# Start-up of the attention kernel: one-pass gain broadcast, split first weight load, and a reordered first Q block

A Trainium2 kernel in raw Bass, reviewed for correctness before it was run.

## The reference

~~~python
import jax, jax.numpy as jnp
from jax import lax
import numpy as np
D_MODEL = 1024
BATCH = 1
SEQ = 512
DEPTH = 1
SGU_WIDTH = D_MODEL
SGU_GROUPS = 8
SGU_GROUP_DIM = SGU_WIDTH // SGU_GROUPS
CHUNK = 128
HEAD_DIM = 64
N_Q_HEADS = D_MODEL // HEAD_DIM
N_KV_HEADS = N_Q_HEADS // 4
Q_PER_KV = N_Q_HEADS // N_KV_HEADS
WINDOW = 128
BLOCK = 128
ROPE_DIM = HEAD_DIM // 4
ROPE_THETA = 500000.0
ATTN_WIDTH = N_Q_HEADS * HEAD_DIM
KV_WIDTH = N_KV_HEADS * HEAD_DIM
D_FF = 4 * D_MODEL
EPS = 1e-6
IN_SPLITS = (SGU_WIDTH, SGU_WIDTH, ATTN_WIDTH, KV_WIDTH, KV_WIDTH, D_MODEL, D_MODEL)
IN_WIDTH = sum(IN_SPLITS)
kernel_name = "hybrid_gated_sgu_swa_sink_block"
def rms_norm(x, g):
    xf = x.astype(jnp.float32)
    y = xf * lax.rsqrt(jnp.mean(xf * xf, axis=-1, keepdims=True) + EPS)
    return (y * g.astype(jnp.float32)).astype(x.dtype)
def layer_norm(x, g, b):
    xf = x.astype(jnp.float32)
    mu = jnp.mean(xf, axis=-1, keepdims=True)
    var = jnp.mean(jnp.square(xf - mu), axis=-1, keepdims=True)
    y = (xf - mu) * lax.rsqrt(var + EPS)
    return (y * g.astype(jnp.float32) + b.astype(jnp.float32)).astype(x.dtype)
def partial_rotary(x, positions):
    inv_freq = ROPE_THETA ** (-jnp.arange(0, ROPE_DIM, 2, dtype=jnp.float32) / ROPE_DIM)
    ang = positions.astype(jnp.float32)[..., None] * inv_freq
    cos = jnp.cos(ang)[:, :, None, :]
    sin = jnp.sin(ang)[:, :, None, :]
    xr = x[..., :ROPE_DIM].astype(jnp.float32)
    x1, x2 = xr[..., : ROPE_DIM // 2], xr[..., ROPE_DIM // 2:]
    rot = jnp.concatenate([x1 * cos - x2 * sin, x2 * cos + x1 * sin], axis=-1).astype(x.dtype)
    return jnp.concatenate([rot, x[..., ROPE_DIM:]], axis=-1)
def chunked_spatial_gating(u, v, ln_g, ln_b, w_s, b_s):
    B, S, _ = v.shape
    n_chunks = S // CHUNK
    vn = layer_norm(v, ln_g, ln_b)
    vc = vn.reshape(B, n_chunks, CHUNK, SGU_GROUPS, SGU_GROUP_DIM)
    causal = jnp.tril(jnp.ones((CHUNK, CHUNK), dtype=bool))
    w = jnp.where(causal[None], w_s, jnp.zeros_like(w_s))
    mixed = jnp.einsum('gts,bcsge->bctge', w, vc) + b_s.T[None, None, :, :, None]
    return u * mixed.reshape(B, S, SGU_WIDTH)
def sliding_window_sink_attention(q, k, v, sinks):
    B, S = q.shape[0], q.shape[1]
    n_blocks = S // BLOCK
    qb = q.reshape(B, n_blocks, BLOCK, N_KV_HEADS, Q_PER_KV, HEAD_DIM)
    kb = k.reshape(B, n_blocks, BLOCK, N_KV_HEADS, HEAD_DIM)
    vb = v.reshape(B, n_blocks, BLOCK, N_KV_HEADS, HEAD_DIM)
    pad = ((0, 0), (1, 0), (0, 0), (0, 0), (0, 0))
    k_band = jnp.concatenate([jnp.pad(kb, pad)[:, :-1], kb], axis=2)
    v_band = jnp.concatenate([jnp.pad(vb, pad)[:, :-1], vb], axis=2)
    scores = jnp.einsum('bnqgrd,bnkgd->bngrqk', qb, k_band).astype(jnp.float32) * (HEAD_DIM ** -0.5)
    blk = jnp.arange(n_blocks)[:, None]
    qpos = blk * BLOCK + jnp.arange(BLOCK)[None, :]
    kpos = (blk - 1) * BLOCK + jnp.arange(2 * BLOCK)[None, :]
    diff = qpos[:, :, None] - kpos[:, None, :]
    allowed = (diff >= 0) & (diff < WINDOW) & (kpos[:, None, :] >= 0)
    scores = jnp.where(allowed[None, :, None, None], scores, jnp.float32(-1e30))
    sink = sinks.astype(jnp.float32).reshape(N_KV_HEADS, Q_PER_KV)[None, None, :, :, None, None]
    m = jnp.maximum(jnp.max(scores, axis=-1, keepdims=True), sink)
    p = jnp.exp(scores - m)
    denom = jnp.sum(p, axis=-1, keepdims=True) + jnp.exp(sink - m)
    p = (p / denom).astype(v.dtype)
    out = jnp.einsum('bngrqk,bnkgd->bnqgrd', p, v_band)
    return out.reshape(B, S, ATTN_WIDTH)
def hybrid_layer(x, positions, w_in, ln_v_gain, ln_v_bias, w_spatial, b_spatial, sinks,
                 w_a, w_b, w_o, norm_mix_pre, norm_mix_post,
                 w_ff_in, w_ff_out, norm_ff_pre, norm_ff_post):
    B, S, _ = x.shape
    h = rms_norm(x, norm_mix_pre)
    proj = h @ w_in
    offs = np.cumsum(IN_SPLITS)[:-1].tolist()
    u, v_sgu, q, k, v_att, gate_a, gate_b = jnp.split(proj, offs, axis=-1)
    a = chunked_spatial_gating(jax.nn.gelu(u), jax.nn.gelu(v_sgu), ln_v_gain, ln_v_bias, w_spatial, b_spatial)
    q = partial_rotary(q.reshape(B, S, N_Q_HEADS, HEAD_DIM), positions)
    k = partial_rotary(k.reshape(B, S, N_KV_HEADS, HEAD_DIM), positions)
    v_att = v_att.reshape(B, S, N_KV_HEADS, HEAD_DIM)
    att = sliding_window_sink_attention(q, k, v_att, sinks)
    merged = jax.nn.sigmoid(gate_a) * (a @ w_a) + jax.nn.sigmoid(gate_b) * (att @ w_b)
    x = x + rms_norm(merged @ w_o, norm_mix_post)
    hf = rms_norm(x, norm_ff_pre)
    ff = jnp.square(jax.nn.relu(hf @ w_ff_in)) @ w_ff_out
    return x + rms_norm(ff, norm_ff_post)
def setup_inputs(seed: int = 0) -> dict:
    key = jax.random.key(seed)
    ks = jax.random.split(key, 20)
    f32 = jnp.float32
    def nrm(k, shape, scale):
        return jax.random.normal(k, shape, dtype=f32) * scale
    def gain(k, shape):
        return 1.0 + 0.05 * jax.random.normal(k, shape, dtype=f32)
    x = jax.random.normal(ks[0], (BATCH, SEQ, D_MODEL), dtype=f32)
    offset = jax.random.randint(ks[1], (BATCH, 1), 0, 4096, dtype=jnp.int32)
    positions = offset + jnp.arange(SEQ, dtype=jnp.int32)[None, :]
    return {
        "x": x,
        "positions": positions,
        "w_in": nrm(ks[2], (DEPTH, D_MODEL, IN_WIDTH), D_MODEL ** -0.5),
        "ln_v_gain": gain(ks[3], (DEPTH, SGU_WIDTH)),
        "ln_v_bias": nrm(ks[4], (DEPTH, SGU_WIDTH), 0.02),
        "w_spatial": nrm(ks[5], (DEPTH, SGU_GROUPS, CHUNK, CHUNK), CHUNK ** -0.5),
        "b_spatial": gain(ks[6], (DEPTH, SGU_GROUPS, CHUNK)),
        "sinks": nrm(ks[7], (DEPTH, N_Q_HEADS), 0.5),
        "w_a": nrm(ks[8], (DEPTH, SGU_WIDTH, D_MODEL), SGU_WIDTH ** -0.5),
        "w_b": nrm(ks[9], (DEPTH, ATTN_WIDTH, D_MODEL), ATTN_WIDTH ** -0.5),
        "w_o": nrm(ks[10], (DEPTH, D_MODEL, D_MODEL), D_MODEL ** -0.5),
        "norm_mix_pre": gain(ks[11], (DEPTH, D_MODEL)),
        "norm_mix_post": gain(ks[12], (DEPTH, D_MODEL)),
        "w_ff_in": nrm(ks[13], (DEPTH, D_MODEL, D_FF), D_MODEL ** -0.5),
        "w_ff_out": nrm(ks[14], (DEPTH, D_FF, D_MODEL), D_FF ** -0.5),
        "norm_ff_pre": gain(ks[15], (DEPTH, D_MODEL)),
        "norm_ff_post": gain(ks[16], (DEPTH, D_MODEL)),
    }
def reference(x, positions, w_in, ln_v_gain, ln_v_bias, w_spatial, b_spatial, sinks,
              w_a, w_b, w_o, norm_mix_pre, norm_mix_post,
              w_ff_in, w_ff_out, norm_ff_pre, norm_ff_post):
    for l in range(DEPTH):
        x = hybrid_layer(x, positions, w_in[l], ln_v_gain[l], ln_v_bias[l], w_spatial[l], b_spatial[l],
                         sinks[l], w_a[l], w_b[l], w_o[l], norm_mix_pre[l], norm_mix_post[l],
                         w_ff_in[l], w_ff_out[l], norm_ff_pre[l], norm_ff_post[l])
    return x
_drawn_inputs = setup_inputs
def setup_inputs(seed=0):
    import zlib
    import numpy as np
    out = dict(_drawn_inputs(seed))
    spreads = {}
    factors = {'ln_v_gain': 2.96, 'ln_v_bias': 7.304, 'sinks': 8.0}
    for name, (base, spread) in spreads.items():
        noise = np.random.default_rng([zlib.crc32(name.encode()), seed]).standard_normal(out[name].shape)
        drawn = base * np.exp(spread * noise) if base else spread * noise
        out[name] = __import__('jax').numpy.asarray(drawn.astype(out[name].dtype))
    for name, factor in factors.items():
        out[name] = (out[name] * factor).astype(out[name].dtype)
    return out
~~~

## The kernel before

This version passed the check below.

Parts that the change does not touch are left out, as marked.

~~~python
import itertools
from contextlib import ExitStack
import numpy as np
import concourse.bass as bass
from concourse import mybir
F32 = mybir.dt.float32
F32R = mybir.dt.float32r
I32 = mybir.dt.int32
ACT = mybir.ActivationFunctionType
ALU = mybir.AluOpType
P = 128
D = 1024
S = 512
TT = S // P
KT = D // P
HD = 64
NQ = D // HD
NKV = NQ // 4
QPK = NQ // NKV
NH = NQ + NKV
ROT = HD // 4 // 2
GROUPS = 8
FF = 4 * D
IN_W = 3 * D + 2 * NKV * HD + 2 * D
EPS = 1e-6
SCRATCH = 2048
ROOT_MEAN = D ** -0.5
STEP_B = 28
NEG = -1e30
WARM_FIRST = 9
WARM_UP = 12
G_ROWS = 4
G_COLS = D // G_ROWS
SLOTS = 4
UNIT = KT * P
COL = 512
C_U, C_V, C_Q = 0, D, 2 * D
C_KV = C_Q + D
C_GATES = C_KV + 2 * NKV * HD
U_QKV = 0
U_SIDE = U_QKV + 12
SIDE = 3 * KT
U_VSGU = U_SIDE + SIDE
U_WB = U_VSGU + 8
U_WA = U_WB + 8
U_WO = U_WA + 8
U_FF = U_WO + 8
CHUNKS = 4
FF_UNITS = FF // P // CHUNKS
PAIRS = FF_UNITS // 2
PRODUCTS = ["P1", "P5", "P6", "P7", "P4", "P3", "P2"]
ITEMS = FF_UNITS + 2 * len(PRODUCTS)
UNITS = U_FF + CHUNKS * ITEMS
LAST_TWO = [(CHUNKS - 1, "P3"), (CHUNKS - 1, "P2")]
LEFT = {"P1": 0, "P2": 1, "P4": 2, "P5": 3, "P6": 4, "P7": 5, "P3": 6}
ROTATING = ["P1", "P6", "P4", "P2"]
SUMS = ["T1a", "T3a", "T1b", "T3b", "T2a", "T2b", "T4a", "T4b"]
# ... lines 58 to 68 left out
def _pe_counts():
    unit_done, bank_done, n = {}, {}, 0
    def columns(first, units):
        nonlocal n
        for u in range(first, first + units):
            n += 1
            unit_done[u] = bank_done[u, 0] = n
    def rows(first, units, inside=SLOTS):
        nonlocal n
        last = first + units - 1
# ... lines 79 to 124 left out
UNIT_DONE, BANK_DONE = _pe_counts()
BLOCK_COUNTS = SLOTS - 1 + TT
A_SIDE = 2 * TT
A_VSGU = A_SIDE + SIDE
A_WO = A_VSGU + 2 * TT
A_FF = A_WO + TT
V_KV = 0
V_WB = V_KV + TT
V_WA = V_WB + KT
V_WO = V_WA + KT
V_FF = V_WO + TT
Q_MIX = TT - 1
T_QK = TT
QK_TILES = KT + NKV // 2
T_FF = T_QK + QK_TILES
SIDE_AHEAD = 4
QK_ORDER = [KT, KT + 1] + list(range(KT))
def tiles_turned(n):
    return enumerate(QK_ORDER[(0, 2, 5, 8)[n]:(2, 5, 8, 10)[n]], (0, 2, 5, 8)[n])
STEPS = TT * NKV
SLOT_COUNT = STEPS + 2
WO_ORDER = {
# ... lines 147 to 156 left out
SQX_BEFORE, SQ_BEFORE = _before("sq", "sqx"), _before("sqx", "sq")
K_STEPS = [7] * NKV + [9] * NKV + [10] * (STEPS - 2 * NKV) + [10, 6]
# ... lines 159 to 172 left out
TWO_PI = _two_pi_parts()
ROUND = 1.5 * 2.0 ** 23
PI32 = 3.1415925
INV_FREQ = [float(np.float32(500000.0 ** (-2 * i / (2 * ROT)))) for i in range(ROT)]
def hybrid_block(nc, x, positions, w_in, ln_v_gain, ln_v_bias, w_spatial, b_spatial, sinks, w_a, w_b,
# ... lines 178 to 185 left out
    with ExitStack() as ctx:
        def sem(name):
            return ctx.enter_context(nc.semaphore(name))
        def keep(name, shape, dt=F32):
            return ctx.enter_context(nc.sbuf_tensor(name, shape, dt))
# ... lines 191 to 194 left out
        def group(stack, spec):
            return [stack.enter_context(nc.sbuf_tensor(n, s, d)) for n, s, d in spec]
# ... lines 197 to 201 left out
        ctx.enter_context(nc.sbuf_tensor("region_a", [P, PAIRS * 11 * 2 * P], F32))
# ... lines 203 to 232 left out
        with ExitStack() as a:
            kT_hi, kT_lo, v_pair, o_part, o_sum, scores_sb, gates, probs, pT_hi, pT_lo, u_sb = group(a, [
                ("kT_hi", [P, NKV, S], F32R), ("kT_lo", [P, NKV, S], F32R),
                ("v_pair", [P, TT, NKV, 2 * HD], F32R), ("o_part", [P, 2, 2, P], F32),
                ("o_sum", [P, 2, 2, P], F32), ("scores_sb", [P, QPK, 2 * P], F32),
                ("gates", [P, 2 * KT, S], F32), ("probs", [P, QPK, 2 * P], F32),
                ("pT_hi", [P, 2, QPK * P], F32R), ("pT_lo", [P, 2, QPK * P], F32R),
                ("u_sb", [P, KT, S], F32)])
        with ExitStack() as a:
            x0, _, g_rows, g_hi, g_lo, pick, pick_r, _, qk = group(a, [
                ("x0", [P, TT, D], F32), ("pad0", [P, 4096], F32), ("g_rows", [P, G_COLS], F32),
                ("g_hi", [P, G_COLS], F32R), ("g_lo", [P, G_COLS], F32R), ("pick", [P, G_ROWS, P // 4], F32),
                ("pick_r", [P, G_ROWS, P], F32R), ("pad1", [P, 640], F32),
                ("qk", [P, TT, NH, HD], F32)])
            rot = [None] * 4
            rot[0], rot[1], rot[2], rot[3] = group(a, [(f"rot{i}", [P, TT, NQ, ROT], F32) for i in range(4)])
        with ExitStack() as a:
            v_sgu, ln_g, ln_b, b_s, w_s, _, w_mix = group(a, [
                ("v_sgu", [P, TT, D], F32), ("ln_g", [P, D], F32), ("ln_b", [P, D], F32),
                ("b_s", [P, GROUPS, P], F32), ("w_s", [P, GROUPS, P], F32),
                ("pad2", [P, 2 * KT, S], F32), ("w_mix", [P, GROUPS, P], F32)])
        with ExitStack() as a:
# ... lines 255 to 260 left out
                ("sum2", [P, 2, COL], F32), ("s_raw", [P, 4, 2 * P], F32), ("ff_act", [P, 4, S], F32),
                ("op_lo", [P, PAIRS, 3, 2 * P], F32R), ("g_ff_post", [P, D], F32), ("down_raw", [P, PAIRS, 2, D], F32)])
        with ExitStack() as a:
            _, mix = group(a, [("pad3", [P, 19456], F32), ("mix", [P, TT, D], F32)])
        ctx.enter_context(nc.sbuf_tensor("region_b", [P, 23552], F32))
        acc = ctx.enter_context(nc.psum_tensor("acc", [P, 4, COL], F32))
        aux = ctx.enter_context(nc.psum_tensor("aux", [P, 4, COL], F32))
        x_in = [sem(f"x_in{t}") for t in range(TT)]
        g_rows_in = sem("g_rows_in")
        pick_made, pick_spread, g_hi_made, g_lo_made, g_spread = (sem(n) for n in (
            "pick_made", "pick_spread", "g_hi_made", "g_lo_made", "g_spread"))
        consts_in = sem("consts_in")
        wo_in = sem("wo_in")
        ws_in = sem("ws_in")
        sgu_in = sem("sgu_in")
        x_again = sem("x_again")
        g_ff_in = sem("g_ff_in")
        w_loaded = [sem(f"w_loaded{j}") for j in range(SLOTS)]
        stored = sem("stored")
        hi_made, lo_made = sem("hi_made"), sem("lo_made")
        pe_done, acc_to_act, acc_to_dve = sem("pe_done"), sem("acc_to_act"), sem("acc_to_dve")
        pool_consts = sem("pool_consts")
        rstd_made = sem("rstd_made")
        w_mix_made = sem("w_mix_made")
        ssq_dve, ssq_act = sem("ssq_dve"), sem("ssq_act")
        ssq_x1 = sem("ssq_x1")
        half_scaled = sem("half_scaled")
        normed = sem("normed")
        turned, turned_hi, turned_lo = sem("turned"), sem("turned_hi"), sem("turned_lo")
# ... lines 290 to 321 left out
        def stationary(ring, j):
            return ring[:, j].rearrange("p (k n) -> p k n", k=KT)
        def moving(ring, j):
            return ring[:, j].rearrange("p (k n) -> p k n", n=COL)
        @block.sync
        def _(sp):
            def slot_free(u):
                sp.wait_ge(lo_made, u - SLOTS + 1)
            def load_columns(j, w, col):
                sp.dma_start(stationary(w_raw, j), w[:, 0:KT, col]).then_inc(w_loaded[j], 16)
            def load_rows(j, w, k, col):
                sp.dma_start(moving(w_raw, j), w[:, k:k + 2, col]).then_inc(w_loaded[j], 16)
            def load_x(t):
                sp.dma_start(x0[:, t], x_v[:, t]).then_inc(x_in[t], 16)
            load_x(0)
            load_x(1)
            for j in (0, 1):
                load_rows(j, w_in_v, 2 * j, slice(C_Q, C_Q + COL))
            load_x(2)
            load_x(3)
            for j in (2, 3):
                load_rows(j, w_in_v, 2 * j, slice(C_Q, C_Q + COL))
            sp.dma_start(pos_i[:], pos_v, allow_slow_non_contiguous=True).then_inc(consts_in, 16)
            sp.dma_start(sink_b[:], sinks[0:1, :].to_broadcast([P, NQ])).then_inc(consts_in, 16)
            with sp.Fori(1, 3) as b:
                for j in range(SLOTS):
                    slot_free(b * SLOTS + j)
# ... lines 349 to 362 left out
            sp.dma_start(w_s[:], w_spatial[0].rearrange("g t s -> t g s")).then_inc(ws_in, 16)
            sp.dma_start(ln_g[:], ln_v_gain[0:1, :].to_broadcast([P, D])).then_inc(sgu_in, 16)
            sp.dma_start(ln_b[:], ln_v_bias[0:1, :].to_broadcast([P, D])).then_inc(sgu_in, 16)
            sp.dma_start(b_s[:], b_spatial[0:1].to_broadcast([P, GROUPS, P])).then_inc(sgu_in, 16)
            with sp.Fori(0, 2) as i:
                for j in range(SLOTS):
# ... lines 369 to 375 left out
            sp.dma_start(x1[:], x_v[:, :, :]).then_inc(x_again, 16)
            sp.dma_start(g_mix_post[:], norm_mix_post[0:1, :].to_broadcast([P, D])).then_inc(wo_in, 16)
            sp.dma_start(g_ff_pre[:], norm_ff_pre[0:1, :].to_broadcast([P, D])).then_inc(wo_in, 16)
            with sp.Fori(0, 2) as b:
                for j in range(SLOTS):
                    slot_free(b * SLOTS + (U_WO + j))
                    load_rows(j, w_o_v, 2 * j, bass.ds(b * COL, COL))
            def load_up(m):
                c, n = divmod(m, FF_UNITS)
                if n >= SLOTS:
                    sp.wait_ge(lo_made, U_FF + ff_unit(m - 4 if n < 6 else m - 2) + 1)
                elif c == 0:
                    slot_free(U_FF + m)
                elif n < 2:
                    sp.wait_ge(lo_made, U_FF + ff_unit(c * FF_UNITS - 2 + n) + 1)
                else:
                    sp.wait_ge(lo_made, U_FF + product_item(c - 1, "P4", n - 2) + 1)
                load_columns(up_slot(m), w_ff_in_v, slice(m * P, (m + 1) * P))
            def load_down(c, j):
                if c:
                    sp.wait_ge(lo_made, U_FF + item(c, 0))
                elif j >= 2:
                    sp.wait_ge(turned, T_FF + TT)
                k = c * FF_UNITS + 2 * j
                sp.dma_start(down_raw[:, j], w_ff_out_v[:, k:k + 2, :]).then_inc(down_loaded[j], 16)
            for c in range(CHUNKS):
# ... lines 402 to 411 left out
                if c == 0:
                    for t in (2, 3):
                        sp.wait_ge(x1_made, t + 1)
                        sp.dma_start(out_v[:, t], x1[:, t]).then_inc(x1_stored, 16)
                    sp.wait_ge(pe_done, UNIT_DONE[U_FF - 1])
                    sp.dma_start(g_ff_post[:], norm_ff_post[0:1, :].to_broadcast([P, D])).then_inc(g_ff_in, 16)
            for n, (t, h) in enumerate(((0, 1), (0, 0), (1, 1), (1, 0))):
                cols = slice(h * COL, (h + 1) * COL)
# ... lines 420 to 423 left out
        def _(pool):
            steps = [0]
            def after(ins):
                steps[0] += 1
                ins.then_inc(pool_step, 1)
                pool.wait_ge(pool_step, steps[0])
            after(nc.gpsimd.memset(neg_half[:], -0.5))
            after(nc.gpsimd.memset(ident[:], 0.0))
            nc.gpsimd.affine_select(out=ident[:], in_=ident[:], compare_op=ALU.not_equal, fill=1.0, base=0,
                                    pattern=[[-1, P]], channel_multiplier=1).then_inc(pool_consts, 1)
            after(nc.gpsimd.memset(pick[0:G_ROWS], 0.0))
            nc.gpsimd.affine_select(out=pick[0:G_ROWS], in_=pick[0:G_ROWS], compare_op=ALU.not_equal, fill=1.0,
                                    base=0, pattern=[[-1, G_ROWS], [0, P // 4]],
                                    channel_multiplier=1).then_inc(pick_made, 1)
            def power(norm, t, signal):
                nc.gpsimd.tensor_tensor(rstd[:, norm, t:t + 1], var_eps[:, norm, t:t + 1], neg_half[:],
                                        ALU.pow).then_inc(signal, 1)
            def inv_sqrt(mean, norm, t, signal):
                after(nc.gpsimd.tensor_scalar(var_eps[:, norm, t:t + 1], mean, EPS, None, ALU.add))
                power(norm, t, signal)
            for t in range(TT):
                pool.wait_ge(ssq_act if t else ssq_dve, max(t, 1))
                inv_sqrt(ssq[:, 0, t:t + 1], 0, t, rstd_made)
            for i in range(ROT):
                last = nc.gpsimd.memset(inv_freq[:, i:i + 1], INV_FREQ[i])
            last.then_inc(pool_consts, 1)
            after(nc.gpsimd.memset(mask[:], 0.0))
            after(nc.gpsimd.affine_select(out=mask[:], in_=mask[:], compare_op=ALU.is_gt, fill=NEG, base=0,
                                          pattern=[[1, 2 * P]], channel_multiplier=-1))
            nc.gpsimd.affine_select(out=mask[:], in_=mask[:], compare_op=ALU.is_ge, fill=NEG, base=P,
                                    pattern=[[-1, 2 * P]], channel_multiplier=1).then_inc(pool_consts, 1)
            def part(pT, block):
                pattern, sign, op = ([[0, QPK], [-1, P]], 1, ALU.is_gt) if block == 0 else (
# ... lines 457 to 460 left out
            for s in range(NKV, STEPS):
                pool.wait_ge(pT_hi_made, s + 1)
                after(part(pT_hi, 0))
                pool.wait_ge(pT_lo_made, s + 1)
                part(pT_hi, 1)
                part(pT_lo, 0).then_inc(pT_masked, 1)
                pool.wait_ge(pT_masked, 2 * (s - NKV) + 1)
                part(pT_lo, 1).then_inc(pT_masked, 1)
            pool.wait_ge(ws_copied, 2)
            nc.gpsimd.affine_select(out=w_mix[:], in_=w_mix[:], compare_op=ALU.is_ge, fill=0.0, base=0,
                                    pattern=[[0, GROUPS], [1, P]], channel_multiplier=-1).then_inc(w_mix_made, 1)
            for t in range(TT):
                pool.wait_ge(ln_var, t + 1)
                inv_sqrt(ln_mv[:, t, 1:2], 1, t, rstd_made)
            def halves(part, norm, t, signal):
# ... lines 476 to 478 left out
            def first_half(part, counted):
                pool.wait_ge(ssq_act, counted)
                after(nc.gpsimd.tensor_scalar(ssq_eps[:, part // 4], ssq[:, part], EPS, None, ALU.add))
            first_half(1, Q_MIX + TT)
            for kind, t in WO_ORDER["pool"]:
                if kind == "mix":
                    pool.wait_ge(ssq_act, Q_MIX + TT + t + 1)
                    halves(1, 2, t, rstd_mix)
                else:
                    pool.wait_ge(ssq_x1, t + 1)
                    inv_sqrt(ssq[:, 3, t:t + 1], 3, t, rstd_x1)
            def ff_rstd(t, squared):
                pool.wait_ge(ff_squared, squared)
                after(nc.gpsimd.tensor_tensor(var_eps[:, 4, t:t + 1], ssq_eps[:, 1, t:t + 1],
                                              ssq[:, 4, t:t + 1], ALU.add))
                power(4, t, rstd_ff)
            def ff_half(tiles, squared):
                pool.wait_ge(ff_squared, squared)
                nc.gpsimd.tensor_scalar(ssq_eps[:, 1, tiles], ssq[:, 5, tiles], EPS, None, ALU.add).then_inc(half_ready, 1)
            def add_out(n, src, t, half):
                pool.wait_ge(scaled, n + 1)
                nc.gpsimd.dma_start(out_v[:, t, half * COL:(half + 1) * COL], src,
                                    accum_op=ALU.add).then_inc(added, 16)
            ff_half(slice(2, 4), 2)
            pool.wait_ge(half_ready, 1)
            ff_rstd(2, 3)
            ff_rstd(3, 4)
            pool.wait_ge(x1_stored, 16 * 2)
            add_out(0, sum6[:, 0], 2, 1)
            add_out(1, sum4[:, 0], 2, 0)
            ff_half(slice(0, 1), 5)
            pool.wait_ge(half_ready, 2)
            ff_rstd(0, 6)
            add_out(2, sum6[:, 1], 3, 1)
            add_out(3, sum4[:, 1], 3, 0)
            ff_half(slice(1, 2), 7)
            pool.wait_ge(last_squared, 2)
            power(4, 1, rstd_ff)
            pool.wait_ge(added, 16 * 4)
        @block.scalar
        def _(act):
            def round_unit(j, loads, used):
                act.wait_ge(w_loaded[j], loads)
                if used is not None:
                    act.wait_ge(pe_done, used)
                nc.scalar.activation(w_hi[:, j], w_raw[:, j], ACT.Copy).then_inc(hi_made, 1)
            def hi_of(u):
                round_unit(u % SLOTS, 16 * (u // SLOTS + 1), UNIT_DONE[u - SLOTS] if u >= SLOTS else None)
            def hi_after(i, u, per=SLOTS):
                counts = UNIT_DONE[u + per] - UNIT_DONE[u]
                round_unit(u % SLOTS, i * (16 * per // SLOTS) + 16 * (u // SLOTS + 2), i * counts + UNIT_DONE[u])
            act.dma_start(g_rows[0:G_ROWS], norm_mix_pre[0].rearrange("(r n) -> r n", n=G_COLS)).then_inc(g_rows_in, 16)
            def turned_tile(t):
                p = 2 * (t % 2)
                return aux[:, p:p + 2].rearrange("p a (k s) -> p (a k) s", s=P)
            def turn_hi(base, t, hi):
                act.wait_ge(turned, base + t + 1)
                nc.scalar.activation(hi[:, :, t * P:(t + 1) * P], turned_tile(t), ACT.Copy).then_inc(turned_hi, 1)
            def square(t):
                act.wait_ge(x_in[t], 16)
                if t > 1:
                    act.wait_ge(ssq_act, t - 1)
                nc.scalar.activation(probs[:].rearrange("p h k -> p (h k)"), x0[:, t], ACT.Square, scale=ROOT_MEAN,
                                     accum_out=ssq[:, 0, t:t + 1]).then_inc(ssq_act, 1)
            act.wait_ge(g_rows_in, 16)
            nc.scalar.activation(g_hi[0:G_ROWS], g_rows[0:G_ROWS], ACT.Copy).then_inc(g_hi_made, 1)
            square(1)
            hi_of(0)
            turn_hi(0, 0, actB_hi)
            turn_hi(0, 1, actB_hi)
            square(2)
            hi_of(1)
            square(3)
            turn_hi(0, 2, actB_hi)
            turn_hi(0, 3, actB_hi)
            hi_of(2)
            hi_of(3)
            act.wait_ge(angles, 2)
            nc.scalar.activation(sin_t[:], sin_arg[:], ACT.Sin).then_inc(sincos, 1)
            nc.scalar.activation(cos_t[:], cos_arg[:], ACT.Sin).then_inc(sincos, 1)
            def q_out(b, t):
                act.wait_ge(pe_done, BANK_DONE[(b + 1) * SLOTS - 1, t])
                nc.scalar.activation(qk[:, t, b * 8:(b + 1) * 8, :], acc[:, t].rearrange("p (h d) -> p h d", d=HD),
                                     ACT.Copy, scale=HD ** -0.5).then_inc(acc_to_act, 1)
            for b in range(2):
                for j in range(SLOTS):
# ... lines 565 to 568 left out
            for j in range(SLOTS):
                if j == SLOTS - 1:
                    for t in range(TT):
                        act.wait_ge(pe_done, BANK_DONE[U_SIDE - 1, t])
                        kv = acc[:, t].rearrange("p (c g d) -> p c g d", c=2, d=HD)
                        nc.scalar.activation(qk[:, t, NQ:NH], kv[:, 0], ACT.Copy)
                        nc.scalar.activation(v_pair[:, t, :, 0:HD], kv[:, 1], ACT.Copy).then_inc(v_hi_made, 1)
                hi_of(2 * SLOTS + j + SLOTS)
            def side_out(n):
                act.wait_ge(pe_done, UNIT_DONE[U_SIDE + n])
                dst = gates[:, n] if n < 2 * KT else u_sb[:, n - 2 * KT]
                nc.scalar.activation(dst, acc[:, n % 2], ACT.Copy).then_inc(acc_to_act, 1)
                hi_of(U_SIDE + n + SLOTS)
            for n in range(SIDE_AHEAD):
# ... lines 583 to 593 left out
            for slot in range(SLOT_COUNT):
# ... lines 595 to 606 left out
                if 1 <= slot <= STEPS:
                    s = slot - 1
                    act.wait_ge(pT_done, s + 1)
                    nc.scalar.activation(pT_hi[:, 1], aux[:, 2 + s % 2], ACT.Copy).then_inc(pT_hi_made, 1)
                if slot < STEPS:
                    s = slot
# ... lines 613 to 618 left out
                if slot >= 2:
# ... lines 620 to 622 left out
                    nc.scalar.activation(actA_hi[:, 2 * g:2 * g + 2, P * b:P * b + P], o_sum[:, s % 2],
                                         ACT.Copy).then_inc(o_hi_made, 1)
            act.wait_ge(acc_to_act, A_VSGU)
            for b in range(2):
# ... lines 627 to 695 left out
            def hi_down(c, name, h):
# ... lines 697 to 703 left out
                act.wait_ge(pe_done, UNIT_DONE[U_FF + r - SLOTS])
                nc.scalar.activation(moving(w_hi, r % SLOTS), right_raw(name, h), ACT.Copy).then_inc(hi_made, 1)
            def hi_ahead(r):
                c, n = divmod(r + SLOTS, ITEMS)
# ... lines 708 to 714 left out
            def ff_square(n, src, half, t):
# ... lines 716 to 718 left out
                nc.scalar.activation(ff_act[:, 0], src, ACT.Square, scale=ROOT_MEAN,
                                     accum_out=ssq[:, 4 + half, t:t + 1]).then_inc(ff_squared, 1)
            for c in range(CHUNKS):
                for n in range(FF_UNITS):
                    m, j = c * FF_UNITS + n, n // 2
                    act.wait_ge(pe_done, UNIT_DONE[U_FF + item(c, n)])
                    if m >= 4:
                        act.wait_ge(op_lo_made, 3 * ((m - 4) // 2 + 1))
                    bank = n % (4 if c == 0 else 2)
                    nc.scalar.activation(ff_act[:, m % 4], acc[:, bank], ACT.Relu).then_inc(relu_made, 1)
                    hi_ahead(item(c, n))
                    act.wait_ge(sq_made, m + 1)
                    if n % 2 == 0:
                        nc.scalar.activation(op_hi[:, j, 0], ff_act[:, m % 4, 0:2 * P],
                                             ACT.Copy).then_inc(op_hi_made, 1)
                    else:
                        nc.scalar.activation(op_hi[:, j, 1:3].rearrange("p a s -> p (a s)"), ff_act[:, m % 4],
                                             ACT.Copy).then_inc(op_hi_made, 1)
                        act.wait_ge(s_made, 4 * (c * PAIRS + j + 1))
                        nc.scalar.activation(op_hi[:, j, 3:7].rearrange("p a s -> p (a s)"),
                                             s_raw[:].rearrange("p a s -> p (a s)"),
                                             ACT.Copy).then_inc(op_hi_made, 1)
                for name in PRODUCTS:
                    hi_ahead(product_item(c, name, 0))
                    if c == 0 and name in ROTATING:
                        dst = {"P1": sum1, "P6": sum6, "P4": sum4, "P2": sum2}[name]
                        for p in range(2):
                            act.wait_ge(pe_done, BANK_DONE[U_FF + product_item(c, name, 1), p])
                            nc.scalar.activation(dst[:, p], acc[:, p], ACT.Copy).then_inc(taken, 1)
                    if c == CHUNKS - 1 and name == "P4":
                        for p in range(2):
# ... lines 750 to 758 left out
        def _(dve):
            steps = [0]
            def after(ins):
                steps[0] += 1
                ins.then_inc(dve_step, 1)
                dve.wait_ge(dve_step, steps[0])
            def lo_of(u, j):
                dve.wait_ge(hi_made, u + 1)
                nc.vector.tensor_tensor(w_lo[:, j], w_raw[:, j], w_hi[:, j].bitcast(F32),
                                        ALU.subtract).then_inc(lo_made, 1)
            def turned_tile(t):
                p = 2 * (t % 2)
                return aux[:, p:p + 2].rearrange("p a (k s) -> p (a k) s", s=P)
            def turn_lo(base, t, hi, lo):
                dve.wait_ge(turned_hi, base + t + 1)
                at = (slice(None), slice(None), slice(t * P, (t + 1) * P))
                nc.vector.tensor_tensor(lo[at], turned_tile(t), hi[at].bitcast(F32), ALU.subtract).then_inc(turned_lo, 1)
            dve.wait_ge(pick_made, 1)
            nc.vector.tensor_copy(pick_r[0:G_ROWS].rearrange("p r (a b) -> p r a b", a=4),
                                  pick[0:G_ROWS].unsqueeze(2).to_broadcast([G_ROWS, G_ROWS, 4, P // 4])).then_inc(pick_spread, 1)
            dve.wait_ge(g_hi_made, 1)
            nc.vector.tensor_tensor(g_lo[0:G_ROWS], g_rows[0:G_ROWS], g_hi[0:G_ROWS].bitcast(F32),
                                    ALU.subtract).then_inc(g_lo_made, 1)
            dve.wait_ge(x_in[0], 16)
            nc.vector.tensor_tensor_reduce(scores_sb[:].rearrange("p h k -> p (h k)"), x0[:, 0], x0[:, 0],
                                           1.0 / D, 0.0, ALU.mult, ALU.add, ssq[:, 0, 0:1]).then_inc(ssq_dve, 1)
            def norm(t):
                dve.wait_ge(rstd_made, t + 1)
                nc.vector.scalar_tensor_tensor(x0[:, t], x0[:, t], rstd[:, 0, t:t + 1],
                                               acc[:, 2:4].rearrange("p a n -> p (a n)"), ALU.mult,
                                               ALU.mult).then_inc(normed, 1)
            dve.wait_ge(g_spread, 1)
            norm(0)
            norm(1)
            lo_of(0, 0)
            turn_lo(0, 0, actB_hi, actB_lo)
            turn_lo(0, 1, actB_hi, actB_lo)
            norm(2)
            lo_of(1, 1)
            norm(3)
            turn_lo(0, 2, actB_hi, actB_lo)
            turn_lo(0, 3, actB_hi, actB_lo)
            lo_of(2, 2)
            lo_of(3, 3)
            def stt(o, a, s, b, op0=ALU.mult, op1=ALU.add):
                after(nc.vector.scalar_tensor_tensor(o, a, s, b, op0, op1))
            def ts(o, a, s1, s2, op0, op1=ALU.bypass):
                if s2 is None:
# ... lines 807 to 822 left out
            for arg, shift in ((sin_arg, 0.0), (cos_arg, np.pi / 2)):
# ... lines 824 to 827 left out
                stt(arg[:], turns[:], float(np.float32(2 * np.pi)) - 2 * np.pi, arg[:])
                nc.vector.tensor_scalar(arg[:], arg[:], -PI32, PI32, ALU.max, ALU.min).then_inc(angles, 1)
            after(nc.vector.tensor_scalar(neg_sink[:], sink_b[:], -1.0, None, ALU.mult))
            with dve.Fori(0, 2) as b:
                for j in range(SLOTS):
                    lo_of(b * SLOTS + (SLOTS + j), j)
            def rotate(h0, h1):
# ... lines 835 to 845 left out
                nc.vector.tensor_tensor(r1, x1c, x2s, ALU.subtract)
                nc.vector.tensor_tensor(r2, x2c, x1s, ALU.add).then_inc(rotated, 1)
            lo_of(3 * SLOTS, 0)
            dve.wait_ge(sincos, 2)
# ... lines 850 to 853 left out
            for t in range(TT):
                dve.wait_ge(v_hi_made, t + 1)
                nc.vector.tensor_tensor(v_pair[:, t, :, HD:2 * HD],
                                        acc[:, t, 2 * P:4 * P].rearrange("p (g d) -> p g d", d=HD),
                                        v_pair[:, t, :, 0:HD].bitcast(F32), ALU.subtract).then_inc(acc_to_dve, 1)
            rotate(NQ, NH)
            lo_of(3 * SLOTS + 3, 3)
# ... lines 861 to 1176 left out
            for part, bank in ((0, 1), (1, 2)):
# ... lines 1178 to 1187 left out
                nc.vector.tensor_tensor_reduce(ff_act[:, 1, cols], sum2[:, 1, cols], sum2[:, 1, cols], 1.0 / D, so_far,
                                               ALU.mult, ALU.add, total).then_inc(last_squared, 1)
                if part == 0:
                    add_x1(0, 0)
# ... lines 1192 to 1195 left out
        def _(pe):
            def product(o, a, b, first, last):
                (a_hi, a_lo), (b_hi, b_lo) = a, b
                nc.tensor.matmul(o, a_hi, b_hi, start=first, stop=False)
                nc.tensor.matmul(o, a_hi, b_lo, start=False, stop=False)
                return nc.tensor.matmul(o, a_lo, b_hi, start=False, stop=last)
            def columns_unit(j, acts, bank, ks=range(KT)):
                hi, lo = stationary(w_hi, j), stationary(w_lo, j)
                for k in ks:
                    m = product(acc[:, bank], (hi[:, k], lo[:, k]), (acts[0][:, k], acts[1][:, k]),
                                k == 0, k == KT - 1)
                return m
            def rows_step(j, acts, k0, t, first, last):
                hi, lo = moving(w_hi, j), moving(w_lo, j)
                for q in range(2):
# ... lines 1211 to 1214 left out
            def rows_block(acts, first_unit, units=SLOTS, bank_free=None, acts_ready=None):
                for n in range(units):
                    pe.wait_ge(lo_made, first_unit + (n + 1))
                    if acts_ready:
                        acts_ready(n)
                    for t in range(TT):
# ... lines 1221 to 1223 left out
                        if n == units - 1 or t == TT - 1:
                            m.then_inc(pe_done, 1)
            actA, actB = (actA_hi, actA_lo), (actB_hi, actB_lo)
            def turn_tile(base, tile, t):
                pe.wait_ge(normed, (TT if base else 0) + t + 1)
                if t >= 2:
                    pe.wait_ge(turned_lo, base + t - 1)
                for k in range(KT):
                    m = nc.tensor.transpose(aux[:, 2 * (t % 2) + k // 4, (k % 4) * P:(k % 4 + 1) * P],
                                            tile[:, t, k * P:(k + 1) * P], ident[:])
                m.then_inc(turned, 1)
            pe.wait_ge(pool_consts, 1)
            for _ in range(WARM_FIRST):
                nc.tensor.transpose(acc[:, 1, 0:P], ident[:], ident[:])
            pe.wait_ge(pick_spread, 1)
            pe.wait_ge(g_lo_made, 1)
            for r in range(G_ROWS):
                bank = acc[:, 2 + r // 2, (r % 2) * G_COLS:(r % 2 + 1) * G_COLS]
                nc.tensor.matmul(bank, pick_r[0:G_ROWS, r], g_hi[0:G_ROWS], start=True, stop=False)
                m = nc.tensor.matmul(bank, pick_r[0:G_ROWS, r], g_lo[0:G_ROWS], start=False, stop=True)
            m.then_inc(g_spread, 1)
            for _ in range(WARM_UP):
                nc.tensor.transpose(acc[:, 1, 0:P], ident[:], ident[:])
            turn_tile(0, x0, 0)
            turn_tile(0, x0, 1)
            def both_high(n, t):
                pe.wait_ge(hi_made, n + 1)
                pe.wait_ge(turned_hi, t + 1)
                for q in range(2):
                    nc.tensor.matmul(acc[:, t], actB_hi[:, 2 * n + q, t * P:(t + 1) * P], moving(w_hi, n)[:, q],
                                     start=n == 0 and q == 0, stop=False)
            def weight_low(n, t):
                pe.wait_ge(lo_made, n + 1)
                for q in range(2):
                    m = nc.tensor.matmul(acc[:, t], actB_hi[:, 2 * n + q, t * P:(t + 1) * P], moving(w_lo, n)[:, q],
                                         start=False, stop=False)
                return m
            def x_low(n, t):
                pe.wait_ge(turned_lo, t + 1)
                for q in range(2):
                    m = nc.tensor.matmul(acc[:, t], actB_lo[:, 2 * n + q, t * P:(t + 1) * P], moving(w_hi, n)[:, q],
                                         start=False, stop=False)
                return m
            for t in range(2):
                both_high(0, t)
                weight_low(0, t)
                x_low(0, t)
            for t in range(2):
                both_high(1, t)
                x_low(1, t)
            turn_tile(0, x0, 2)
            weight_low(1, 0)
            weight_low(1, 1)
            turn_tile(0, x0, 3)
            for t in (2, 3):
                for n in range(2):
                    both_high(n, t)
                    weight_low(n, t)
                    m = x_low(n, t)
                    if t == TT - 1:
                        m.then_inc(pe_done, 1)
            for n in (2, 3):
                pe.wait_ge(lo_made, n + 1)
                for t in range(TT):
                    m = rows_step(n, actB, 2 * n, t, False, n == 3)
                    if n == 3 or t == TT - 1:
                        m.then_inc(pe_done, 1)
            with pe.Fori(1, 3) as b:
                rows_block(actB, b * SLOTS, bank_free=lambda t: pe.wait_ge(acc_to_act, b * TT + (t + 1 - TT)))
            def side_k(n, k):
                if k == 0:
                    pe.wait_ge(lo_made, U_SIDE + n + 1)
                    if n < 2:
                        pe.wait_ge(acc_to_dve, V_KV + n + 1)
                    else:
                        pe.wait_ge(acc_to_act, A_SIDE + n - 1)
                m = columns_unit(n % SLOTS, actB, n % 2, [k])
                if k == KT - 1:
                    m.then_inc(pe_done, 1)
            for n in range(SIDE_AHEAD):
                for k in range(KT):
# ... lines 1305 to 1431 left out
            BANKS = {"P1": acc[:, 0:2], "P6": acc[:, 0:2], "P4": acc[:, 0:2], "P2": acc[:, 0:2],
# ... lines 1433 to 1505 left out
INPUTS = ["x", "positions", "w_in", "ln_v_gain", "ln_v_bias", "w_spatial", "b_spatial", "sinks", "w_a", "w_b",
          "w_o", "norm_mix_pre", "norm_mix_post", "w_ff_in", "w_ff_out", "norm_ff_pre", "norm_ff_post"]
def kernel(**inputs):
# ... lines 1509 to 1512 left out
    for name in INPUTS:
        a = np.ascontiguousarray(inputs[name])
        arrays[f"in_{name}"] = a
        args.append(nc.dram_tensor(f"in_{name}", a.shape, mybir.dt.from_np(a.dtype), kind="ExternalInput").ap())
    result = nc.dram_tensor("out", (1, S, D), F32, kind="ExternalOutput").ap()
# ... lines 1518 to 1521 left out
~~~

## The change

The change shortens the path from the first loads to the first projections. The high and low parts of the gain now sit in one zero-filled operand at partitions 0-3 and 32-35, so each quarter of the gain is spread by one matmul instead of two. The first weight unit is loaded, rounded and split in two halves so work on it can begin earlier. EPS is folded into the first tile's sum of squares. The first block's matmuls on TensorE are interleaved with the x transposes so that the engine waits less for ScalarE and VectorE.

~~~diff
--- before.py
+++ after.py
@@ -27,9 +27,10 @@
 ROOT_MEAN = D ** -0.5
 STEP_B = 28
 NEG = -1e30
 WARM_FIRST = 9
-WARM_UP = 12
+WARM_UP = 13
+LOW_ROWS = 32
 G_ROWS = 4
 G_COLS = D // G_ROWS
 SLOTS = 4
 UNIT = KT * P
@@ -238,12 +239,12 @@
                 ("gates", [P, 2 * KT, S], F32), ("probs", [P, QPK, 2 * P], F32),
                 ("pT_hi", [P, 2, QPK * P], F32R), ("pT_lo", [P, 2, QPK * P], F32R),
                 ("u_sb", [P, KT, S], F32)])
         with ExitStack() as a:
-            x0, _, g_rows, g_hi, g_lo, pick, pick_r, _, qk = group(a, [
+            x0, _, g_rows, g_parts, pick, pick_r, _, qk = group(a, [
                 ("x0", [P, TT, D], F32), ("pad0", [P, 4096], F32), ("g_rows", [P, G_COLS], F32),
-                ("g_hi", [P, G_COLS], F32R), ("g_lo", [P, G_COLS], F32R), ("pick", [P, G_ROWS, P // 4], F32),
-                ("pick_r", [P, G_ROWS, P], F32R), ("pad1", [P, 640], F32),
+                ("g_parts", [P, G_COLS], F32R), ("pick", [P, G_ROWS, P // 4], F32),
+                ("pick_r", [P, G_ROWS, P], F32R), ("pad1", [P, 896], F32),
                 ("qk", [P, TT, NH, HD], F32)])
             rot = [None] * 4
             rot[0], rot[1], rot[2], rot[3] = group(a, [(f"rot{i}", [P, TT, NQ, ROT], F32) for i in range(4)])
         with ExitStack() as a:
@@ -266,18 +267,20 @@
         acc = ctx.enter_context(nc.psum_tensor("acc", [P, 4, COL], F32))
         aux = ctx.enter_context(nc.psum_tensor("aux", [P, 4, COL], F32))
         x_in = [sem(f"x_in{t}") for t in range(TT)]
         g_rows_in = sem("g_rows_in")
-        pick_made, pick_spread, g_hi_made, g_lo_made, g_spread = (sem(n) for n in (
-            "pick_made", "pick_spread", "g_hi_made", "g_lo_made", "g_spread"))
+        pick_made, pick_spread, parts_empty, g_hi_made, g_lo_made, g_spread = (sem(n) for n in (
+            "pick_made", "pick_spread", "parts_empty", "g_hi_made", "g_lo_made", "g_spread"))
         consts_in = sem("consts_in")
         wo_in = sem("wo_in")
         ws_in = sem("ws_in")
         sgu_in = sem("sgu_in")
         x_again = sem("x_again")
         g_ff_in = sem("g_ff_in")
         w_loaded = [sem(f"w_loaded{j}") for j in range(SLOTS)]
         stored = sem("stored")
+        w_first = sem("w_first")
+        first_hi, first_lo = sem("first_hi"), sem("first_lo")
         hi_made, lo_made = sem("hi_made"), sem("lo_made")
         pe_done, acc_to_act, acc_to_dve = sem("pe_done"), sem("acc_to_act"), sem("acc_to_dve")
         pool_consts = sem("pool_consts")
         rstd_made = sem("rstd_made")
@@ -334,10 +337,11 @@
             def load_x(t):
                 sp.dma_start(x0[:, t], x_v[:, t]).then_inc(x_in[t], 16)
             load_x(0)
             load_x(1)
-            for j in (0, 1):
-                load_rows(j, w_in_v, 2 * j, slice(C_Q, C_Q + COL))
+            sp.dma_start(moving(w_raw, 0)[:, 0], w_in_v[:, 0, C_Q:C_Q + COL]).then_inc(w_first, 16)
+            sp.dma_start(moving(w_raw, 0)[:, 1], w_in_v[:, 1, C_Q:C_Q + COL]).then_inc(w_loaded[0], 16)
+            load_rows(1, w_in_v, 2, slice(C_Q, C_Q + COL))
             load_x(2)
             load_x(3)
             for j in (2, 3):
                 load_rows(j, w_in_v, 2 * j, slice(C_Q, C_Q + COL))
@@ -430,20 +434,27 @@
             after(nc.gpsimd.memset(neg_half[:], -0.5))
             after(nc.gpsimd.memset(ident[:], 0.0))
             nc.gpsimd.affine_select(out=ident[:], in_=ident[:], compare_op=ALU.not_equal, fill=1.0, base=0,
                                     pattern=[[-1, P]], channel_multiplier=1).then_inc(pool_consts, 1)
-            after(nc.gpsimd.memset(pick[0:G_ROWS], 0.0))
-            nc.gpsimd.affine_select(out=pick[0:G_ROWS], in_=pick[0:G_ROWS], compare_op=ALU.not_equal, fill=1.0,
-                                    base=0, pattern=[[-1, G_ROWS], [0, P // 4]],
-                                    channel_multiplier=1).then_inc(pick_made, 1)
+            after(nc.gpsimd.memset(pick[:], 0.0))
+            for first in (0, LOW_ROWS):
+                ones = nc.gpsimd.affine_select(out=pick[:], in_=pick[:], compare_op=ALU.not_equal, fill=1.0,
+                                               base=-first, pattern=[[-1, G_ROWS], [0, P // 4]],
+                                               channel_multiplier=1)
+                if first:
+                    ones.then_inc(pick_made, 1)
+                else:
+                    after(ones)
             def power(norm, t, signal):
                 nc.gpsimd.tensor_tensor(rstd[:, norm, t:t + 1], var_eps[:, norm, t:t + 1], neg_half[:],
                                         ALU.pow).then_inc(signal, 1)
             def inv_sqrt(mean, norm, t, signal):
                 after(nc.gpsimd.tensor_scalar(var_eps[:, norm, t:t + 1], mean, EPS, None, ALU.add))
                 power(norm, t, signal)
-            for t in range(TT):
-                pool.wait_ge(ssq_act if t else ssq_dve, max(t, 1))
+            pool.wait_ge(ssq_dve, 1)
+            power(0, 0, rstd_made)
+            for t in range(1, TT):
+                pool.wait_ge(ssq_act, t)
                 inv_sqrt(ssq[:, 0, t:t + 1], 0, t, rstd_made)
             for i in range(ROT):
                 last = nc.gpsimd.memset(inv_freq[:, i:i + 1], INV_FREQ[i])
             last.then_inc(pool_consts, 1)
@@ -540,19 +551,23 @@
                     act.wait_ge(ssq_act, t - 1)
                 nc.scalar.activation(probs[:].rearrange("p h k -> p (h k)"), x0[:, t], ACT.Square, scale=ROOT_MEAN,
                                      accum_out=ssq[:, 0, t:t + 1]).then_inc(ssq_act, 1)
             act.wait_ge(g_rows_in, 16)
-            nc.scalar.activation(g_hi[0:G_ROWS], g_rows[0:G_ROWS], ACT.Copy).then_inc(g_hi_made, 1)
+            act.wait_ge(parts_empty, 1)
+            nc.scalar.activation(g_parts[0:G_ROWS], g_rows[0:G_ROWS], ACT.Copy).then_inc(g_hi_made, 1)
             square(1)
-            hi_of(0)
+            act.wait_ge(w_first, 16)
+            nc.scalar.activation(moving(w_hi, 0)[:, 0], moving(w_raw, 0)[:, 0], ACT.Copy).then_inc(first_hi, 1)
+            act.wait_ge(w_loaded[0], 16)
+            nc.scalar.activation(moving(w_hi, 0)[:, 1], moving(w_raw, 0)[:, 1], ACT.Copy).then_inc(hi_made, 1)
             turn_hi(0, 0, actB_hi)
             turn_hi(0, 1, actB_hi)
+            hi_of(1)
             square(2)
-            hi_of(1)
             square(3)
+            hi_of(2)
             turn_hi(0, 2, actB_hi)
             turn_hi(0, 3, actB_hi)
-            hi_of(2)
             hi_of(3)
             act.wait_ge(angles, 2)
             nc.scalar.activation(sin_t[:], sin_arg[:], ACT.Sin).then_inc(sincos, 1)
             nc.scalar.activation(cos_t[:], cos_arg[:], ACT.Sin).then_inc(sincos, 1)
@@ -772,30 +787,37 @@
             def turn_lo(base, t, hi, lo):
                 dve.wait_ge(turned_hi, base + t + 1)
                 at = (slice(None), slice(None), slice(t * P, (t + 1) * P))
                 nc.vector.tensor_tensor(lo[at], turned_tile(t), hi[at].bitcast(F32), ALU.subtract).then_inc(turned_lo, 1)
+            nc.vector.memset(g_parts[:].bitcast(F32), 0.0).then_inc(parts_empty, 1)
             dve.wait_ge(pick_made, 1)
-            nc.vector.tensor_copy(pick_r[0:G_ROWS].rearrange("p r (a b) -> p r a b", a=4),
-                                  pick[0:G_ROWS].unsqueeze(2).to_broadcast([G_ROWS, G_ROWS, 4, P // 4])).then_inc(pick_spread, 1)
+            nc.vector.tensor_copy(pick_r[:].rearrange("p r (a b) -> p r a b", a=4),
+                                  pick[:].unsqueeze(2).to_broadcast([P, G_ROWS, 4, P // 4])).then_inc(pick_spread, 1)
+            dve.wait_ge(parts_empty, 1)
             dve.wait_ge(g_hi_made, 1)
-            nc.vector.tensor_tensor(g_lo[0:G_ROWS], g_rows[0:G_ROWS], g_hi[0:G_ROWS].bitcast(F32),
-                                    ALU.subtract).then_inc(g_lo_made, 1)
+            nc.vector.tensor_tensor(g_parts[LOW_ROWS:LOW_ROWS + G_ROWS], g_rows[0:G_ROWS],
+                                    g_parts[0:G_ROWS].bitcast(F32), ALU.subtract).then_inc(g_lo_made, 1)
             dve.wait_ge(x_in[0], 16)
             nc.vector.tensor_tensor_reduce(scores_sb[:].rearrange("p h k -> p (h k)"), x0[:, 0], x0[:, 0],
-                                           1.0 / D, 0.0, ALU.mult, ALU.add, ssq[:, 0, 0:1]).then_inc(ssq_dve, 1)
+                                           1.0 / D, EPS, ALU.mult, ALU.add, var_eps[:, 0, 0:1]).then_inc(ssq_dve, 1)
             def norm(t):
                 dve.wait_ge(rstd_made, t + 1)
                 nc.vector.scalar_tensor_tensor(x0[:, t], x0[:, t], rstd[:, 0, t:t + 1],
                                                acc[:, 2:4].rearrange("p a n -> p (a n)"), ALU.mult,
                                                ALU.mult).then_inc(normed, 1)
             dve.wait_ge(g_spread, 1)
             norm(0)
             norm(1)
-            lo_of(0, 0)
+            dve.wait_ge(first_hi, 1)
+            nc.vector.tensor_tensor(moving(w_lo, 0)[:, 0], moving(w_raw, 0)[:, 0], moving(w_hi, 0)[:, 0].bitcast(F32),
+                                    ALU.subtract).then_inc(first_lo, 1)
+            dve.wait_ge(hi_made, 1)
+            nc.vector.tensor_tensor(moving(w_lo, 0)[:, 1], moving(w_raw, 0)[:, 1], moving(w_hi, 0)[:, 1].bitcast(F32),
+                                    ALU.subtract).then_inc(lo_made, 1)
             turn_lo(0, 0, actB_hi, actB_lo)
             turn_lo(0, 1, actB_hi, actB_lo)
+            lo_of(1, 1)
             norm(2)
-            lo_of(1, 1)
             norm(3)
             turn_lo(0, 2, actB_hi, actB_lo)
             turn_lo(0, 3, actB_hi, actB_lo)
             lo_of(2, 2)
@@ -1238,24 +1260,30 @@
             pe.wait_ge(pick_spread, 1)
             pe.wait_ge(g_lo_made, 1)
             for r in range(G_ROWS):
                 bank = acc[:, 2 + r // 2, (r % 2) * G_COLS:(r % 2 + 1) * G_COLS]
-                nc.tensor.matmul(bank, pick_r[0:G_ROWS, r], g_hi[0:G_ROWS], start=True, stop=False)
-                m = nc.tensor.matmul(bank, pick_r[0:G_ROWS, r], g_lo[0:G_ROWS], start=False, stop=True)
+                m = nc.tensor.matmul(bank, pick_r[:, r], g_parts[:], start=True, stop=True)
             m.then_inc(g_spread, 1)
             for _ in range(WARM_UP):
                 nc.tensor.transpose(acc[:, 1, 0:P], ident[:], ident[:])
             turn_tile(0, x0, 0)
             turn_tile(0, x0, 1)
             def both_high(n, t):
                 pe.wait_ge(hi_made, n + 1)
+                if n == 0:
+                    pe.wait_ge(first_hi, 1)
                 pe.wait_ge(turned_hi, t + 1)
                 for q in range(2):
                     nc.tensor.matmul(acc[:, t], actB_hi[:, 2 * n + q, t * P:(t + 1) * P], moving(w_hi, n)[:, q],
                                      start=n == 0 and q == 0, stop=False)
             def weight_low(n, t):
-                pe.wait_ge(lo_made, n + 1)
+                if n == 0:
+                    pe.wait_ge(first_lo, 1)
+                else:
+                    pe.wait_ge(lo_made, n + 1)
                 for q in range(2):
+                    if n == 0 and q == 1:
+                        pe.wait_ge(lo_made, 1)
                     m = nc.tensor.matmul(acc[:, t], actB_hi[:, 2 * n + q, t * P:(t + 1) * P], moving(w_lo, n)[:, q],
                                          start=False, stop=False)
                 return m
             def x_low(n, t):
@@ -1263,32 +1291,45 @@
                 for q in range(2):
                     m = nc.tensor.matmul(acc[:, t], actB_lo[:, 2 * n + q, t * P:(t + 1) * P], moving(w_hi, n)[:, q],
                                          start=False, stop=False)
                 return m
-            for t in range(2):
+            both_high(0, 0)
+            weight_low(0, 0)
+            both_high(0, 1)
+            x_low(0, 0)
+            weight_low(0, 1)
+            both_high(1, 0)
+            x_low(0, 1)
+            x_low(1, 0)
+            both_high(1, 1)
+            x_low(1, 1)
+            weight_low(1, 0)
+            turn_tile(0, x0, 2)
+            weight_low(1, 1)
+            both_high(2, 0)
+            turn_tile(0, x0, 3)
+            x_low(2, 0)
+            both_high(2, 1)
+            x_low(2, 1)
+            for t in (2, 3):
                 both_high(0, t)
                 weight_low(0, t)
-                x_low(0, t)
+                both_high(1, t)
+                weight_low(1, t)
+                m = x_low(0, t)
+                if t == TT - 1:
+                    m.then_inc(pe_done, 1)
+                m = x_low(1, t)
+                if t == TT - 1:
+                    m.then_inc(pe_done, 1)
             for t in range(2):
-                both_high(1, t)
-                x_low(1, t)
-            turn_tile(0, x0, 2)
-            weight_low(1, 0)
-            weight_low(1, 1)
-            turn_tile(0, x0, 3)
+                weight_low(2, t)
             for t in (2, 3):
-                for n in range(2):
-                    both_high(n, t)
-                    weight_low(n, t)
-                    m = x_low(n, t)
-                    if t == TT - 1:
-                        m.then_inc(pe_done, 1)
-            for n in (2, 3):
-                pe.wait_ge(lo_made, n + 1)
-                for t in range(TT):
-                    m = rows_step(n, actB, 2 * n, t, False, n == 3)
-                    if n == 3 or t == TT - 1:
-                        m.then_inc(pe_done, 1)
+                m = rows_step(2, actB, 4, t, False, False)
+            m.then_inc(pe_done, 1)
+            pe.wait_ge(lo_made, SLOTS)
+            for t in range(TT):
+                rows_step(3, actB, 6, t, False, True).then_inc(pe_done, 1)
             with pe.Fori(1, 3) as b:
                 rows_block(actB, b * SLOTS, bank_free=lambda t: pe.wait_ge(acc_to_act, b * TT + (t + 1 - TT)))
             def side_k(n, k):
                 if k == 0:
~~~

## The check

The check is the build for the chip, then a run in the instruction-level simulator with its race detector on. The run must end, and the outputs must be finite and agree with the reference within bounds. The ways it can end:

A. it passes
B. a data race: two accesses to the same memory (SBUF, PSUM or DRAM) that nothing orders, a PSUM bank conflict among them
C. a semaphore race: a wait that different increments can meet, or an increment or clear that is not ordered with a wait and can change what the wait sees
D. deadlock or hang: instructions wait on each other for ever, whether the build finds the cycle, the simulator stops, or the run times out
E. NaN or inf turns up in an output or on the way
F. wrong values: finite, but they differ from the reference by more than the check allows
G. a read of memory that was never written or still holds another tile's data, or an access out of bounds
H. the build refuses the kernel: no space, an operand or instruction that the hardware rules do not allow, or a check of the builder such as low-precision accumulation
I. the chip stops the program with an error

## The review, before the run

**Gain spread (`g_parts`, `pick`, `pick_r`).** This is the newest data path.
- VectorE zeroes all of `g_parts` and raises `parts_empty`. ScalarE waits for it before writing rows 0-3.
- VectorE waits for `parts_empty` and `g_hi_made` before writing rows 32-35. TensorE waits for `pick_spread` and `g_lo_made`.
- Every row of both 128-row operands is therefore written before the matmul.
- The selects test `p - r - first`, giving ones at p = r and p = r + 32. The product is 1·hi + 1·lo, as before.
- `pick` is ordered by `after(memset)`, `after(ones)`, then `pick_made`.
- The subtraction reads two inputs at partition 0 and writes at 32. The inputs share a quadrant, so the Trainium skill's VectorE page on mismatched input quadrants does not apply.

**Overlay.** Old sizes are 3·256+128+512+640 = 2048 words; new are 2·256+128+512+896 = 2048. `qk` keeps its offset. The early `gates` writes cover this span, but they wait on `pe_done`, which follows the spread matmuls.

**First weight unit.**
- The halves are disjoint 512-word runs on separate semaphores. `w_loaded[0]` still gains 16, so later thresholds `16 * (u // SLOTS + 1)` hold.
- `hi_made` and `lo_made` each rise once, on the second half.
- `slot_free(4)` waits `lo_made` ≥ 1. The first-half subtraction precedes it in the same VectorE queue. The old code already relied on that: the `qk` copy without a signal is covered by the next copy's `v_hi_made`.
- `both_high(0, t)` waits for both signals. `weight_low(0, t)` waits `first_lo` for q=0 and `lo_made` for q=1.

**`pe_done` counts.**
- `x_low(0, 3)` gives 1, `x_low(1, 3)` gives 2, the t=3 step of unit 2 gives 3, and the four steps of unit 3 give 4 to 7. That equals `BLOCK_COUNTS` = 3+4.
- At count 1 every use of unit 0 is behind it; at 2 and 3 the same holds for units 1 and 2. Refilling `w_hi` and `w_lo` is safe.

**Coverage of products.**
- Tiles 0 and 1 get `both_high`, `weight_low` and `x_low` for n = 0, 1, 2. Tiles 2 and 3 get them for n = 0, 1, then `rows_step(2, ...)`. All four get `rows_step(3, ...)`.
- Only `both_high(0, t)` starts a bank, and it comes first in each. Nothing is lost or doubled.

**PSUM banks.**
- `norm` reads `acc[:, 2:4]` up to t=3. `both_high(0, 2)` starts bank 2 only after `turn_tile(0, x0, 3)` has waited `normed` ≥ 4.
- `aux` banks 0-1 are rewritten after `turned_lo` ≥ 1, banks 2-3 after ≥ 2. The ScalarE reads are ordered through `turned_hi`.
- Two starts in bank 2 or 3 clear bits, not data (the Trainium skill's PSUM page), and the first group is finished.

**Deadlock.**
- TensorE needs `hi_made` ≥ 3 for `both_high(2, 0)` before it turns tile 3. ScalarE issues `hi_of(2)` before `turn_hi(0, 2, ...)`, so there is no cycle.
- `weight_low(1, 0)` needs `lo_made` ≥ 2 before tile 2 is turned; VectorE runs `lo_of(1, 1)` before `norm(2)`.
- `norm(2)` needs `square(2)`, which follows `hi_of(1)` and turns 0 and 1. `weight_low(2, ...)` waits `lo_made` ≥ 3 after all turns.

**Numerics of tile 0.** EPS is the reduction's initial value. The later `so_far` call uses the same argument as a running start. `var_eps[:, 0, 0:1]` is written before `ssq_dve`, and `power(0, 0, rstd_made)` keeps the `rstd_made` count at four.

**Least trusted place.** `nc.vector.memset(g_parts[:].bitcast(F32), 0.0)` writes a float32r matmul operand through an F32 view. A builder that insists on a float32r producer would refuse it. Zero is exact either way, and no text shown states such a rule. The cross-quadrant write at row 32 is the second doubt.

Chances: A 77%, B 5%, C 2%, D 2%, E 1%, F 3%, G 2%, H 7%, I 1%.
Forecast: A.

## The result

The version passed the check. It also gave the right result on a Trainium2 chip.

## Which parts matter

Each of these was run through the same check:

- the change without its part at lines 338 to 445 (from `for j in (0, 1):`) of the kernel before: read memory that it had not written, or went out of bounds ("RuntimeError: Attempt to read data for sbuf tensor pick (id: 60) accessed memory that's partially uninitialized")
- the change without its part at lines 1251 to 1290 (from `pe.wait_ge(turned_hi, t + 1)`) of the kernel before: passed the check

## Why

The evidence is three runs: the whole change passes and is right on a chip, the change without lines 338 to 445 fails, and the change without lines 1251 to 1290 passes. Variants that were not run are marked so; the rest is read from the code.

**Operands widened from 4 rows to 128.** VectorE now reads `pick[:]` on all 128 partitions into `pick_r`, and the matmul contracts over all of them. GpSimd's `after(nc.gpsimd.memset(pick[:], 0.0))` fills every row, and the two selects then place ones where p = r and where p = r + 32. `pick_made` rises on the second select, and VectorE waits for it.

The run without lines 338 to 445 decides this. The old memset reached only `pick[0:G_ROWS]`, so the wide copy read unwritten rows and the tool named `pick` as "partially uninitialized". That range also holds the split loads of unit 0 and the first tile's rstd wait. The run stopped at `pick`, so it says nothing about those.

`g_parts` is the other half of the product. Its full memset raises `parts_empty`. ScalarE waits for it before writing rows 0-3, and VectorE waits for it before writing rows 32-35. Without the memset, the rows from 4 to 31 and from 36 up would be unwritten under the matmul; not run.

**First weight unit in halves.** `first_hi` and `first_lo` cover the first half. `hi_made` and `lo_made` rise once, on the second half, so later counts do not move. `w_loaded[0]` still gains 16.

In the run without lines 1251 to 1290 TensorE keeps its old order and its only waits for the halves of unit 0 are those on `hi_made` and `lo_made`, and it passes. So with the old order the check does not need `pe.wait_ge(first_hi, 1)`: ScalarE issues the first half's copy before the instruction that raises `hi_made`. The new order without that wait was not run. In the new `weight_low`, `first_lo` allows an earlier start at q = 0. The wait for `lo_made` at q = 1 is what covers the second half; dropping it was not run.

**TensorE order and `pe_done`.** In the new order the first block raises `pe_done` to 1, 2 and 3 at `x_low(0, 3)`, `x_low(1, 3)` and the last `rows_step(2, ...)`, then to 7 through unit 3. The old order also gives seven, each with the same meaning. That agrees with both orders passing.

**The new order needs `hi_of(2)` moved forward on ScalarE.** On TensorE `both_high(2, 0)` stands before `turn_tile(0, x0, 3)` and waits for `hi_made` of 3. On ScalarE `hi_of(2)`, which raises it, stands before `turn_hi(0, 2, actB_hi)`.

Suppose `hi_of(2)` stood in its old place, after `turn_hi(0, 3, actB_hi)`. That turn waits for `turned` of 4, raised by `turn_tile(0, x0, 3)`. TensorE would be held before that tile by `both_high(2, 0)`, whose signal lies behind ScalarE's turn, so neither could move. Not run.

**EPS for tile 0.** The reduction starts from `EPS` and writes `var_eps[:, 0, 0:1]`. `power(0, 0, rstd_made)` reads it after `ssq_dve`. The old loop would have read `ssq[:, 0, 0:1]`, which nothing printed now writes; this pairing was not run alone.

**Not settled.** No run isolates the `g_parts` memset, the EPS change or the ScalarE and VectorE reordering. Lines left out, such as `_pe_counts` in full, are vouched for only by the pass and the chip run.

## On a chip

For this version the gap is closed as far as values go, since the result states that it was right on a Trainium2 chip. The subtraction from rows 0-3 into rows 32-35 has both inputs in one quadrant, and by the Trainium skill's VectorE page a changed output quadrant only makes an instruction wait; the hang which that page describes needs an instruction with two SBUF tensor inputs in different quadrants. Whether the start-up became faster is not shown.

## The review in hindsight

The forecast A was right. The step that decided it was "Every row of both 128-row operands is therefore written before the matmul." The run without lines 338 to 445 confirms the `pick` half of it from the other side: with the narrow memset, the wide read of `pick` fails.

One weak point remains. The review named the memset through `bitcast(F32)` as the least trusted place and gave H 7%, while it never said that the memset of `pick` had been widened, which the run shows to be vital; it listed that memset only for its order. The build accepted the memset.

It also wrote that `both_high(0, t)` "waits for both signals", which is true of the code. The run without the TensorE part passes without `first_hi` there, under the old TensorE order.

The deadlock paragraph checked the right pair, `both_high(2, 0)` against `hi_of(2)`, and closed it by code order.

## What to carry to other kernels

When a change widens an operand, check that every producer in the chain was widened with it; in the run without the widened memset, a memset left at four rows made a 128-row copy read unwritten memory. When one unit is split in two, check that the old counter still rises once per unit, on the half that is issued last, and that each consumer's waits cover the first half too. In this kernel the run with the old TensorE code passed the check on the old counter alone, while the shipped code also waits for `first_hi` and `first_lo`. Do not carry that over to every pair of DMAs: two DMAs issued one after the other on different queues, or with the later one on fewer DMA engines, need not complete in that order, so the waits have to cover both; here those on `w_first` and `w_loaded[0]` cover both halves.
